# A change to a kernel

A Trainium2 kernel in Tile. Each change is traced through the code before it is run; then its result is given, and at the end why.

## The inputs

From the reference program:

~~~python
D_MODEL = 1024
BATCH = 1
SEQ = 1024
DEPTH = 2
A_HEADS = 4
A_KEY_DIM = 128
A_VAL_DIM = 128
A_KEY_WIDTH = A_HEADS * A_KEY_DIM
A_WIDTH = A_HEADS * A_VAL_DIM
HGRN_CHUNK = 64
B_WIDTH = D_MODEL - A_WIDTH
B_BLOCKS = 8
B_BLOCK_DIM = B_WIDTH // B_BLOCKS
B_CONV = 4
RG_C = 8.0
C_HEADS = 16
C_HEAD_DIM = D_MODEL // C_HEADS
Q_BLOCK = 128
D_FF = 2816
FFN_CONV = 3
EPS = 1e-6
N_EVEN = (DEPTH + 1) // 2
N_ODD = DEPTH // 2
EVEN_SIZES = (A_KEY_WIDTH, A_KEY_WIDTH, A_WIDTH, A_WIDTH, B_WIDTH, B_WIDTH)
EVEN_IN = sum(EVEN_SIZES)
ODD_SIZES = (D_MODEL, D_MODEL, D_MODEL, C_HEADS)
ODD_IN = sum(ODD_SIZES)
kernel_name = 'hybrid_hgrn2_rglru_fox_convffn'
_drawn_inputs = setup_inputs
def setup_inputs(seed: int = 0) -> dict:
    key = jax.random.key(seed)
    ks = jax.random.split(key, 20)
    f32 = jnp.float32
    nrm = jax.random.normal
    a0 = jax.random.uniform(ks[11], (N_EVEN, B_WIDTH), f32, 0.9 ** (1.0 / RG_C), 0.999 ** (1.0 / RG_C))
    return {
        'x': nrm(ks[0], (BATCH, SEQ, D_MODEL), f32),
        'norm_gains': 1.0 + 0.1 * nrm(ks[1], (DEPTH, 4, D_MODEL), f32),
        'even_w_in': nrm(ks[2], (N_EVEN, D_MODEL, EVEN_IN), f32) * D_MODEL ** -0.5,
        'hgrn_lb_logits': 0.1 * nrm(ks[3], (DEPTH + 1, A_KEY_WIDTH), f32),
        'hgrn_norm': 1.0 + 0.1 * nrm(ks[4], (N_EVEN, A_WIDTH), f32),
        'rg_conv_w': nrm(ks[5], (N_EVEN, B_CONV, B_WIDTH), f32) * B_CONV ** -0.5,
        'rg_conv_b': 0.01 * nrm(ks[6], (N_EVEN, B_WIDTH), f32),
        'rg_wa': nrm(ks[7], (N_EVEN, B_BLOCKS, B_BLOCK_DIM, B_BLOCK_DIM), f32) * B_BLOCK_DIM ** -0.5,
        'rg_ba': 0.01 * nrm(ks[8], (N_EVEN, B_WIDTH), f32),
        'rg_wx': nrm(ks[9], (N_EVEN, B_BLOCKS, B_BLOCK_DIM, B_BLOCK_DIM), f32) * B_BLOCK_DIM ** -0.5,
        'rg_bx': 0.01 * nrm(ks[10], (N_EVEN, B_WIDTH), f32),
        'rg_lambda': jnp.log(a0) - jnp.log1p(-a0),
        'even_w_out': nrm(ks[12], (N_EVEN, A_WIDTH + B_WIDTH, D_MODEL), f32) * (A_WIDTH + B_WIDTH) ** -0.5,
        'odd_w_in': nrm(ks[13], (N_ODD, D_MODEL, ODD_IN), f32) * D_MODEL ** -0.5,
        'fox_f_bias': jax.random.uniform(ks[14], (N_ODD, C_HEADS), f32, 1.0, 5.0),
        'odd_w_out': nrm(ks[15], (N_ODD, D_MODEL, D_MODEL), f32) * D_MODEL ** -0.5,
        'ffn_w_up': nrm(ks[16], (DEPTH, D_MODEL, 2 * D_FF), f32) * D_MODEL ** -0.5,
        'ffn_conv_w': nrm(ks[17], (DEPTH, FFN_CONV, 2 * D_FF), f32) * FFN_CONV ** -0.5,
        'ffn_conv_b': 0.01 * nrm(ks[18], (DEPTH, 2 * D_FF), f32),
        'ffn_w_down': nrm(ks[19], (DEPTH, D_FF, D_MODEL), f32) * D_FF ** -0.5,
    }
def setup_inputs(seed=0):
    import zlib
    import numpy as np
    out = dict(_drawn_inputs(seed))
    spreads = {}
    factors = {'hgrn_lb_logits': 8.0, 'rg_ba': 34.946, 'rg_bx': 25.755, 'ffn_conv_b': 4.76}
    for name, (base, spread) in spreads.items():
        noise = np.random.default_rng([zlib.crc32(name.encode()), seed]).standard_normal(out[name].shape)
        drawn = base * np.exp(spread * noise) if base else spread * noise
        out[name] = __import__('jax').numpy.asarray(drawn.astype(out[name].dtype))
    for name, factor in factors.items():
        out[name] = (out[name] * factor).astype(out[name].dtype)
    return out
~~~

## The kernel

This version passes the check below. Parts that the changes do not touch are left out, as marked.

~~~python
from contextlib import ExitStack
import concourse.bass as bass
import concourse.tile as tile
from concourse import mybir
from concourse.masks import make_identity
from concourse._compat import with_exitstack
F32 = mybir.dt.float32
F32R = mybir.dt.float32r
I32 = mybir.dt.int32
BF16 = mybir.dt.bfloat16
U8 = mybir.dt.uint8
AF = mybir.ActivationFunctionType
ALU = mybir.AluOpType
AX = mybir.AxisListType
PSUM = bass.MemoryType.PSUM
DRAM = bass.MemoryType.DRAM
P = 128
D = 1024
T = 1024
KT = D // P
HT = 512
NH = T // HT
DFF = 2816
FT = DFF // P
EPS = 1e-6
NEG = -3.0e38
NSLOT = 23
NHALF = 11
KEY_STEPS, SCORE_STEPS, GATE_STEPS, MIX_STEPS, OUT_STEPS = 26, 8, 14, 20, 20
NORM_STEPS, DOWN_NORM_STEPS, TURN_STEPS = (36, 46), (32, 42), 2
ROOT, SPREAD = (5, 4), (7, 7)
PASSES = ((0, 1), (2, 3)), ((0, 1), (2,), (3,))
@with_exitstack
def hybrid_kernel(
    ctx: ExitStack,
    tc: tile.TileContext,
    x: bass.AP,
    x_cols: bass.AP,
    gains: bass.AP,
    gain_cols: bass.AP,
    vecs: bass.AP,
    conv: bass.AP,
    fox_bias: bass.AP,
    w_first: bass.AP,
    w_mix: bass.AP,
    w_gates: bass.AP,
    w_out0: bass.AP,
    w_qkv: bass.AP,
    w_forget: bass.AP,
    w_out1: bass.AP,
    w_up: bass.AP,
    w_down: bass.AP,
    out: bass.AP,
):
    nc = tc.nc
    act, dve, pe, pool = nc.scalar, nc.vector, nc.tensor, nc.gpsimd
    const = ctx.enter_context(tc.tile_pool(name="const", bufs=1))
    dram = ctx.enter_context(tc.tile_pool(name="dram", bufs=1, space=DRAM))
    hpool = ctx.enter_context(tc.tile_pool(name="hpool", bufs=4))
    spool = ctx.enter_context(tc.tile_pool(name="spool", bufs=NSLOT))
    mpool = ctx.enter_context(tc.tile_pool(name="mpool", bufs=NHALF))
    rawp = ctx.enter_context(tc.tile_pool(name="rawp", bufs=3))
    wp = ctx.enter_context(tc.tile_pool(name="wp", bufs=4))
    small = ctx.enter_context(tc.tile_pool(name="small", bufs=3))
    psp = ctx.enter_context(tc.tile_pool(name="psp", bufs=2, space=PSUM))
    low = [False]
    def slot(name, shape=(P, D), dt=F32):
        return spool.tile(list(shape), dt, tag="s4", name=name)
    def half_slot(name, shape=(P, HT), dt=F32):
        return mpool.tile(list(shape), dt, tag="s2", name=name)
    def bank(name):
        return psp.tile([P, HT], F32, tag="b4", name=name, bufs=4)
    def pj():
        return psp.tile([P, HT], F32, tag="pj", name="pj")
    def tr():
        return psp.tile([P, 4, P], F32, tag="tr", name="tr")
    x_rows = [x[0, t * P : (t + 1) * P, :] for t in range(8)]
    out_rows = [out[0, t * P : (t + 1) * P, :] for t in range(8)]
    mids = [
        [dram.tile([P, D], F32, tag=f"mid{i}_{t}", name=f"mid{i}_{t}") for t in range(8)]
        for i in range(3)
    ]
    ident = const.tile([P, P], F32, name="ident")
    make_identity(nc, ident)
    later = []
    def after(n, fn):
        later.append([n, fn])
    def run_later(force=False):
        for it in later:
            it[0] -= 1
        while later:
            due = [it for it in later if force or it[0] <= 0]
            if not due:
                break
            for it in due:
                later.remove(it)
                it[1]()
    def rsqrt(v, n, tagp):
        y = small.tile([P, n], F32, tag=f"ry{n}", name=f"ry_{tagp}")
        c = small.tile([P, n], F32, tag=f"rc{n}", name=f"rc_{tagp}")
        dve.tensor_scalar(
            out=y.bitcast(I32), in0=v.bitcast(I32), scalar1=-0.5, scalar2=float(0x5F3759DF),
            op0=ALU.mult, op1=ALU.add,
        )
        for _ in range(3):
            dve.tensor_tensor(out=c, in0=y, in1=y, op=ALU.mult)
            dve.scalar_tensor_tensor(out=c, in0=c, scalar=-0.5, in1=v, op0=ALU.mult, op1=ALU.mult)
            dve.scalar_tensor_tensor(out=y, in0=c, scalar=1.5, in1=y, op0=ALU.add, op1=ALU.mult)
        return y
    def log1p_into(o, e, tmp, tmp2):
        dve.tensor_scalar(out=tmp, in0=e, scalar1=2.0, scalar2=None, op0=ALU.add)
        dve.reciprocal(out=tmp, in_=tmp)
        dve.tensor_tensor(out=tmp, in0=tmp, in1=e, op=ALU.mult)
        dve.tensor_tensor(out=tmp2, in0=tmp, in1=tmp, op=ALU.mult)
        dve.tensor_scalar(out=o, in0=tmp2, scalar1=1.0 / 15.0, scalar2=None, op0=ALU.mult)
        for n in (13, 11, 9, 7, 5, 3):
            dve.scalar_tensor_tensor(out=o, in0=o, scalar=1.0 / n, in1=tmp2, op0=ALU.add, op1=ALU.mult)
        dve.scalar_tensor_tensor(out=o, in0=o, scalar=1.0, in1=tmp, op0=ALU.add, op1=ALU.mult)
    def load_split(src, a, alloc=None):
        b = HT // a
        raw = rawp.tile([P, a, b], F32, tag="raw", name="raw")
        nc.sync.dma_start(out=raw, in_=src)
        if alloc is None:
            hl = wp.tile([P, 2, a, b], F32R, tag="hl", name="hl")
        else:
            hl = alloc([P, 2, a, b])
        act.copy(hl[:, 0], raw)
        (pool if low[0] else dve).tensor_tensor(out=hl[:, 1], in0=raw, in1=hl[:, 0].bitcast(F32), op=ALU.subtract)
        return hl
    def split(hi, lo, src):
        act.copy(hi, src)
        dve.tensor_tensor(out=lo, in0=src, in1=hi.bitcast(F32), op=ALU.subtract)
    def mm3(o, wh, wl, xh, xl, start, stop):
        pe.matmul(o, wh, xh, start=start, stop=False)
        pe.matmul(o, wh, xl, start=False, stop=False)
        pe.matmul(o, wl, xh, start=False, stop=stop)
    def load_cols(w, alloc=None):
        return [load_split(w[i].rearrange("p (k c) -> p k c", k=4), 4, alloc) for i in range(2)]
    def proj_steps(o, wt, h, half):
        hh, hl = h[half]
        for k in range(KT):
            w = wt[k // 4]
            mm3(o, w[:, 0, k % 4], w[:, 1, k % 4], hh[:, k, :], hl[:, k, :], k == 0, k == KT - 1)
            yield
    def proj_cols(o, wt, h, half):
        for _ in proj_steps(o, wt, h, half):
            run_later()
    def new_half(i):
        return tuple(hpool.tile([P, KT, HT], F32R, tag="hT", name=f"h{s}{i}") for s in "hl")
    def new_h():
        return [new_half(i) for i in range(NH)]
    def gain_bcast(l, i):
        gs = []
        for n in range(2):
            g = half_slot(f"gain{l}{i}")
            nc.gpsimd.dma_start(out=g, in_=gains[l, i, n * HT : (n + 1) * HT].partition_broadcast(P))
            gs.append(g)
        return gs
    def root(a, b):
        nv, y, c = (small.tile([P, 1], F32, tag=f"r{t}", name=f"r{t}") for t in "vyc")
        dve.tensor_scalar(out=a, in0=a, scalar1=D * EPS, scalar2=None, op0=ALU.add)
        dve.tensor_scalar(out=nv, in0=b, scalar1=a, scalar2=-0.5 / D, op0=ALU.add, op1=ALU.mult)
        dve.tensor_scalar(
            out=y.bitcast(I32), in0=nv.bitcast(I32), scalar1=-0.5, scalar2=float(0x5F3759DF - 2**30 - 2**22),
            op0=ALU.mult, op1=ALU.add,
        )
        for _ in range(3):
            dve.tensor_scalar(out=c, in0=y, scalar1=y, scalar2=nv, op0=ALU.mult, op1=ALU.mult)
            dve.scalar_tensor_tensor(out=y, in0=c, scalar=1.5, in1=y, op0=ALU.add, op1=ALU.mult)
        return y
    def moments(n, parts):
        if n == 1:
            return root(*parts)
        ss = small.tile([P, n], F32, tag=f"m{n}", name="ss")
        srcs = parts if isinstance(parts, list) else [parts]
        if len(srcs) == 2:
            dve.tensor_tensor(out=ss, in0=srcs[0], in1=srcs[1], op=ALU.add)
            dve.tensor_scalar(out=ss, in0=ss, scalar1=1.0 / D, scalar2=EPS, op0=ALU.mult, op1=ALU.add)
        else:
            dve.tensor_scalar(out=ss, in0=srcs[0], scalar1=1.0 / D, scalar2=EPS, op0=ALU.mult, op1=ALU.add)
        return rsqrt(ss, n, "m")
    def norm_rows(xts, g, spare=None):
        n = len(xts)
        ss = small.tile([P, n], F32, tag=f"ss{n}", name="ss")
        hts = []
        for i in range(n):
            ht = spare[i] if spare else slot("ht")
            act.activation(out=ht, in_=xts[i], func=AF.Square, accum_out=ss[:, i : i + 1])
            hts.append(ht)
# ... lines 190 to 197 left out
        return hts
    def turns(ts, hts, h):
        def turn(t, ht, q):
            hh, hl = h[t // 4]
            c0 = (t % 4) * P
            tp = tr()
            for k in range(4):
                pe.transpose(tp[:, k, :], ht[:, (4 * q + k) * P : (4 * q + k + 1) * P], ident)
            split(hh[:, 4 * q : 4 * q + 4, c0 : c0 + P], hl[:, 4 * q : 4 * q + 4, c0 : c0 + P], tp)
        return [lambda t=t, ht=ht, q=q: turn(t, ht, q) for t, ht in zip(ts, hts) for q in range(2)]
    def turn_later(ts, hts, h, n):
        for i, fn in enumerate(turns(ts, hts, h)):
            after(n + TURN_STEPS * i, fn)
    def pre_norm(ts, xts, g, h):
        hts = norm_rows(xts, g)
        turn_later(ts, hts, h, NORM_STEPS[ts[0] // 2 % 2])
    def tok_proj(half, tiles, wsrc, xsrc, gpost, dst, tail, early, passes=((0, 1, 2, 3),), beside=None, part=None, kept={}, primed=None):
        nk = len(tiles)
        ss0 = small.tile([P, 4], F32, tag="ss0", name="ss0")
        ss1 = small.tile([P, 4], F32, tag="ss1", name="ss1")
        def product(nh, acc, ks):
            for k in ks:
                w = kept[k] if nh and k in kept else load_split(wsrc(k, nh), 1)
                if beside and nh == 0:
                    beside(k)
                at = tiles[k]
                for tt, o in acc.items():
                    ah = at[:, 0, tt * P : (tt + 1) * P]
                    al = at[:, 1, tt * P : (tt + 1) * P]
                    mm3(o, ah, al, w[:, 0, 0], w[:, 1, 0], k == ks[0], k == ks[-1])
                    run_later()
        acc = {tt: bank("dn") for tt in range(4)}
        product(0, acc, range(nk))
# ... lines 231 to 235 left out
        def squares(tts):
            for tt in tts:
                y1[tt] = slot("y1")
                if part:
                    dve.tensor_tensor(out=y1[tt][:, :HT], in0=acc[tt], in1=part[tt], op=ALU.add)
                    acc[tt] = y1[tt][:, :HT]
                junk = half_slot("junk") if len(tts) == 1 else y1[tt][:, HT:]
                act.activation(out=junk, in_=acc[tt], func=AF.Square, accum_out=ss1[:, tt : tt + 1])
        def gains(tts):
            for tt in tts:
                dve.tensor_tensor(out=y1[tt][:, HT:], in0=acc[tt], in1=gpost[1], op=ALU.mult)
        def load_res(tt):
            xt = slot("xt")
            nc.sync.dma_start(out=xt, in_=xsrc[4 * half + tt])
            return xt
        res, rest = {}, []
        for ps in passes:
            if part:
                acc = dict(enumerate([pj(), pj()] + [tr().rearrange("p a b -> p (a b)") for _ in range(2)]))
                product(1, acc, [nk - 1])
            else:
                acc = {tt: bank("dn") for tt in ps}
                product(1, acc, sorted(range(nk), key=lambda k: (k + 0.5 if k < len(kept) else (k - len(kept) + 0.7) * nk / (nk - len(kept)))))
            if early:
                squares(ps)
                if primed and ps == passes[-1]:
                    primed()
                if primed:
                    res = {tt: load_res(tt) for tt in ps}
                gains(ps)
            for n in range(0, len(ps), 2):
                tts = ps[n : n + 2]
                xts, spare = [], []
                last = len(tts) == 1
                if not early:
                    squares(tts)
                if last:
                    gains(tts)
                cols = slice(tts[0], tts[-1] + 1)
                rs = moments(len(tts), [ss0[:, cols], ss1[:, cols]])
                if not early and not last:
                    gains(tts)
                for i, tt in enumerate(tts):
                    xt = res.pop(tt) if tt in res else load_res(tt)
                    y, r = y1[tt], rs[:, i : i + 1]
                    for cs, src in ((slice(0, HT), y0[tt]), (slice(HT, D), y[:, HT:])):
                        dve.scalar_tensor_tensor(
                            out=y[:, cs], in0=src, scalar=r, in1=xt[:, cs], op0=ALU.mult, op1=ALU.add
                        )
                    if len(tts) == 1:
                        nc.scalar.dma_start(out=dst[4 * half + tt][:, :HT], in_=y[:, :HT])
                        nc.sync.dma_start(out=dst[4 * half + tt][:, HT:], in_=y[:, HT:])
                    else:
                        nc.sync.dma_start(out=dst[4 * half + tt], in_=y)
                    xts.append(y)
# ... lines 291 to 295 left out
    def tail_to(hn, g):
        return lambda ts, xts, _: pre_norm(ts, xts, g, hn)
    def ffn(l, h, xsrc, dst, tail, primed=None):
        gpost = gain_bcast(l, 3)
        cw = cws[l]
        for half in range(NH):
# ... lines 302 to 335 left out
            if half == 0:
                tok_proj(half, acts, wsrc, xsrc, gpost, dst, tail, True)
                continue
            nroom = 4 if l else 2
            room = [hpool.tile([P, 4, 2, 1, HT], F32R, tag="hT", name="wk") for _ in range(nroom)]
            kept = {}
            def keep(k):
                if k < 4 * nroom:
                    kept[k] = load_split(wsrc(k, 1), 1, lambda shape: room[k // 4][:, k % 4])
            tok_proj(half, acts, wsrc, xsrc, gpost, dst, tail, l == 0, passes=PASSES[l], beside=keep, kept=kept, primed=primed)
    fgc = const.tile([P, 3, 4], F32, name="fgc")
    hvec = const.tile([P, 16], F32, name="hvec")
    vec = const.tile([P, 48], F32, name="vec")
    gcol = const.tile([P, KT], F32, name="gcol")
    sph = const.tile([P, 4], F32, name="sph")
    spn = const.tile([P, 4], F32, name="spn")
    cws = [const.tile([P, 4, 2 * FT], F32, name=f"cw{l}") for l in range(2)]
    ones = const.tile([P, P], F32, name="ones")
    fb = const.tile([16, 1], F32, name="fb")
    halo = const.tile([P, 2 * FT, 2], F32, name="halo")
    rh = const.tile([P, 4, 3], F32, name="rh")
    mask = const.tile([P, 4, P], U8, name="mask")
    cmask = const.tile([P, P], U8, name="cmask")
    negs = const.tile([P, P], F32, name="negs")
# ... lines 360 to 362 left out
    def mixer_vectors():
        lbv = vec[:, 0:12].rearrange("p (r h) -> p r h", r=3)
        mx = small.tile([P, 4], F32, tag="mx", name="mx", bufs=1)
        dve.tensor_tensor(out=mx, in0=lbv[:, 0], in1=lbv[:, 1], op=ALU.max)
        dve.tensor_tensor(out=mx, in0=mx, in1=lbv[:, 2], op=ALU.max)
        ex = small.tile([P, 3, 4], F32, tag="ex", name="ex", bufs=1)
        for i in range(3):
            dve.tensor_tensor(out=ex[:, i], in0=lbv[:, i], in1=mx, op=ALU.subtract)
        act.activation(out=ex, in_=ex, func=AF.Exp)
        dve.tensor_tensor(out=mx, in0=ex[:, 0], in1=ex[:, 1], op=ALU.add)
        dve.tensor_tensor(out=mx, in0=mx, in1=ex[:, 2], op=ALU.add)
        dve.reciprocal(out=mx, in_=mx)
        dve.tensor_tensor(out=mx, in0=ex[:, 0], in1=mx, op=ALU.mult)
        for i, (a, b) in enumerate(((0.5, 0.5), (-0.5, 0.5), (0.5, -0.5))):
            dve.tensor_scalar(out=fgc[:, i], in0=mx, scalar1=a, scalar2=b, op0=ALU.mult, op1=ALU.add)
        for dst, src in ((hg, vec[:, 12:16]), (rba, vec[:, 36:40]), (rbx, vec[:, 40:44])):
            dve.tensor_scalar(out=dst, in0=src, scalar1=0.5, scalar2=None, op0=ALU.mult)
    def decay_vectors():
        lam = vec[:, 44:48]
        e = small.tile([P, 4], F32, tag="se", name="se", bufs=1)
        a1 = small.tile([P, 4], F32, tag="sa", name="sa", bufs=1)
        a2 = small.tile([P, 4], F32, tag="sb", name="sb", bufs=1)
        dve.scalar_tensor_tensor(out=e, in0=lam, scalar=-1.0, in1=lam, op0=ALU.mult, op1=ALU.min)
        act.activation(out=e, in_=e, func=AF.Exp)
        log1p_into(sph, e, a1, a2)
        dve.tensor_scalar(out=a1, in0=lam, scalar1=-1.0, scalar2=0.0, op0=ALU.mult, op1=ALU.max)
        dve.scalar_tensor_tensor(out=sph, in0=sph, scalar=2.0, in1=a1, op0=ALU.mult, op1=ALU.add)
        dve.tensor_scalar(out=sph, in0=sph, scalar1=4.0, scalar2=None, op0=ALU.mult)
        dve.tensor_scalar(out=spn, in0=sph, scalar1=-1.0, scalar2=None, op0=ALU.mult)
# ... lines 392 to 394 left out
    def masks():
        mtmp = half_slot("mtmp", (P, 2, 64))
        pool.memset(mtmp, 1.0)
        pool.affine_select(
            out=mtmp, in_=mtmp, pattern=[[64, 2], [1, 64]], compare_op=ALU.is_ge, fill=0.0,
            base=0, channel_multiplier=-1,
        )
        pool.affine_select(
            out=mtmp, in_=mtmp, pattern=[[-64, 2], [0, 64]], compare_op=ALU.is_ge, fill=0.0,
            base=0, channel_multiplier=1,
        )
        for i in range(4):
            dve.tensor_copy(mask[:, i, :], mtmp.rearrange("p a b -> p (a b)"))
        for z in scz:
            pool.memset(z, 0.0)
    vals = [[slot("v", (P, 2, HT)) for _ in range(2)] for _ in range(NH)]
    def value(hd, half, i):
        return vals[half][i // 2][:, i % 2, hd * P : (hd + 1) * P]
    def hgrn_blocks(hd):
        tiles = {}
        c0, c1, n1 = (fgc[:, i, hd : hd + 1] for i in range(3))
        prev = [None]
        def both(nm):
            if nm not in tiles:
                tiles[nm] = slot(nm, (P, NH, HT))
            return tiles[nm]
        def forget(half, o):
            fg = both("fg")[:, half]
            scaled(fg, o, half)
            act.activation(out=fg, in_=fg, func=AF.Tanh, scale=0.5)
            if half:
                decays()
        def decays():
# ... lines 428 to 441 left out
            def turn(half):
                kT = tr()
                for i in range(4):
                    pe.transpose(kT[:, i, :], both("kh")[:, half, i * P : (i + 1) * P], ident)
                act.copy(both("kt")[:, half], kT.rearrange("p a b -> p (a b)"))
            for half in range(NH):
                after(KEY_STEPS + 2 * half, lambda half=half: turn(half))
        def query(half, o):
            q, y = both("q")[:, half], half_slot("s")
            scaled(y, o, half)
            act.activation(out=q, in_=y, func=AF.Tanh, scale=0.5)
            dve.scalar_tensor_tensor(out=q, in0=q, scalar=1.0, in1=y, op0=ALU.add, op1=ALU.mult)
            dve.scalar_tensor_tensor(out=q, in0=q, scalar=0.5, in1=both("fg")[:, half], op0=ALU.mult, op1=ALU.mult)
        def gate(half, o):
            sg = both("sg")[:, half]
            scaled(sg, o, half)
            act.activation(out=sg, in_=sg, func=AF.Tanh, scale=0.5)
            after(SCORE_STEPS, lambda: scores(half))
        def scores(half):
            fg, k1, q, kt = (both(nm)[:, half] for nm in ("fg", "k1", "q", "kt"))
# ... lines 462 to 476 left out
            for n in range(8):
# ... lines 478 to 482 left out
                if prev[0] is None:
                    dve.tensor_copy(s, u)
                else:
                    dve.scalar_tensor_tensor(
                        out=s, in0=prev[0], scalar=fg[:, 64 * n + 63 : 64 * n + 64], in1=u,
                        op0=ALU.mult, op1=ALU.add,
                    )
                prev[0] = s
            after(8, lambda: combine(half, states))
        def combine(half, states):
            q, sg, sc = both("q")[:, half], both("sg")[:, half], scz[half]
# ... lines 494 to 507 left out
            ss = small.tile([P, 4], F32, tag="ss4", name="ss4")
# ... lines 509 to 512 left out
            def finish():
# ... lines 514 to 524 left out
                )
            after(OUT_STEPS, finish)
        return [(4 + hd, forget), (hd, query), (12 + hd, gate)]
    hs = {}
    def rg_x(c):
        cc = slice(c, c + 1)
        bdw = const.tile([P, 2, P], F32, tag="bdw", name="bdw")
        nc.gpsimd.dma_start(out=bdw, in_=w_gates[c].rearrange("p (a b) -> p a b", a=2))
        xfs, gas, gxs, ws = (slot(n, (P, NH, HT)) for n in ("xf", "ga", "gx", "w"))
        def conv(half, o):
            xf, y = xfs[:, half], half_slot("s")
# ... lines 536 to 548 left out
            if not half:
                dve.tensor_copy(rh[:, c, :], o[:, HT - 3 :])
            after(GATE_STEPS, lambda: gates(half))
        def gates(half):
            for gts, w, bias in ((gas, bdw[:, 0], rba), (gxs, bdw[:, 1], rbx)):
# ... lines 554 to 556 left out
            if not half:
                return
            ra, ix, a, w = (t.rearrange("p h c -> p (h c)") for t in (gas, gxs, xfs, ws))
            dve.scalar_tensor_tensor(out=ix, in0=ix, scalar=1.0, in1=a, op0=ALU.add, op1=ALU.mult)
            act.activation(out=a, in_=ra, func=AF.Exp, scale=spn[:, cc], bias=spn[:, cc])
# ... lines 562 to 566 left out
            dve.tensor_tensor_scan(ix, a, w, 0.0, ALU.mult, ALU.add)
            hs[c] = gxs
        return [(16 + c, conv)]
    def rg_y(c):
        def gelu(half, o):
            gy = half_slot("s")
            scaled(gy, o, half)
            act.activation(out=gy, in_=gy, func=AF.Gelu_apprx_tanh)
            def finish():
                dve.tensor_tensor(out=gy, in0=gy, in1=hs[c][:, half], op=ALU.mult)
                m = mix[4 + c][half] = slot("mix", (P, 2, HT), F32R)
                split(m[:, 0], m[:, 1], gy)
            after(MIX_STEPS, finish)
        return [(20 + c, gelu)]
    def block(evac, halves, wt, new=pj):
        for half in halves:
            o = new()
            for _ in proj_steps(o, wt, h, half):
                run_later()
            evac(half, o)
    rb = slot("rb", (P, NH, HT))
    def scaled(y, o, half):
        dve.tensor_tensor(out=y, in0=o, in1=rb[:, half], op=ALU.mult)
    def load_x(half, k, acc):
        xr = half_slot("xr")
        nc.sync.dma_start(out=xr, in_=x_cols[k * P : (k + 1) * P, half * HT : (half + 1) * HT])
        hh, hl = h[half]
        g = gcol[:, k : k + 1]
        act.mul(hh[:, k, :], xr, g)
        dve.scalar_tensor_tensor(
            out=hl[:, k, :], in0=xr, scalar=g, in1=hh[:, k, :].bitcast(F32), op0=ALU.mult, op1=ALU.subtract
        )
        if k == 0:
            act.activation(out=acc, in_=xr, func=AF.Square)
            return
        act.activation(out=xr, in_=xr, func=AF.Square)
        (dve if half else pool).tensor_tensor(out=acc, in0=acc, in1=xr, op=ALU.add)
    def root_squares(half, acc):
        st = tr()
        for t in range(4):
            pe.matmul(st[:, t, 0:2], acc[:, t * P : (t + 1) * P], ones[:, 0:2], start=True, stop=True)
        ss = small.tile([P, 4], F32, tag="rx", name="rx")
        dve.tensor_scalar(out=ss, in0=st[:, :, 0], scalar1=1.0 / D, scalar2=EPS, op0=ALU.mult, op1=ALU.add)
        rs = rsqrt(ss, 4, "x")
        for t in range(4):
            dve.tensor_scalar(
                out=acc[:, t * P : (t + 1) * P], in0=ident, scalar1=rs[:, t : t + 1], scalar2=None, op0=ALU.mult
            )
        def spread():
            o = tr().rearrange("p a b -> p (a b)")
            pe.matmul(o, ones, acc, start=True, stop=True)
            act.copy(rb[:, half], o)
        return rs, spread
    nc.scalar.dma_start(out=gcol, in_=gain_cols)
    pool.memset(ones, 1.0)
    rst = half_slot("rst", (P, HT), BF16)
    pool.memset(rst, 1.0)
    pool.memset(rst.rearrange("p (n c) -> p n c", c=64)[:, :, 0:1], 0.0)
    order = [(hgrn_blocks, hd) for hd in range(4)]
    order += [(fn, c) for c in range(4) for fn in (rg_x, rg_y)]
    with tc.manual_schedule(engines={nc.tensor.engine, nc.sync.engine}):
        accs = [half_slot("acc") for _ in range(NH)]
        ws = []
        for k in range(KT):
            ws.append(load_split(w_first[k].unsqueeze(1), 1, lambda s: slot("w0", s, F32R)))
            load_x(0, k, accs[0])
        nc.sync.dma_start(out=vec, in_=vecs)
        for half in range(NH):
            outs = [pj() if half and t < 2 else bank("py") for t in range(4)]
            hh, hl = h[half]
            for k in range(KT):
                for t, o in enumerate(outs):
                    xh, xl = (a[:, k, t * P : (t + 1) * P] for a in (hh, hl))
                    mm3(o, xh, xl, ws[k][:, 0, 0], ws[k][:, 1, 0], k == 0, k == KT - 1)
                if k == ROOT[half]:
                    rs, spread = root_squares(half, accs[half])
                    if not half:
                        for k2 in range(KT):
                            load_x(1, k2, accs[1])
                if k == SPREAD[half]:
                    spread()
            if SPREAD[half] == 8:
                spread()
            if not half:
                mixer_vectors()
                masks()
            for t, o in enumerate(outs):
                act.mul(vals[half][t // 2][:, t % 2], o, rs[:, t : t + 1])
        for fn, i in order:
            if fn is hgrn_blocks and i == 1:
                for l in range(2):
                    nc.gpsimd.dma_start(out=cws[l], in_=conv[l].rearrange("p (j f) -> p j f", j=4))
                nc.gpsimd.dma_start(out=fb, in_=fox_bias)
                decay_vectors()
            for col, evac in fn(i):
                block(evac, range(NH), load_cols(w_mix[col]), (lambda: bank("py")) if fn is rg_y or evac.__name__ == "query" else pj)
        run_later(True)
    manual = ExitStack()
    manual.enter_context(tc.manual_schedule(engines={nc.tensor.engine}))
    h2 = new_h()
    gpost = gain_bcast(0, 1)
    tail = tail_to(h2, gain_bcast(0, 2))
    for half in range(NH):
        tok_proj(
            half, [mix[k][half] for k in range(8)],
            lambda k, nh: w_out0[k * P : (k + 1) * P, nh * HT : (nh + 1) * HT].unsqueeze(1),
            x_rows, gpost, mids[0], tail, half == 0,
        )
    h3 = [new_half(0)]
    od = [[dram.tile([P, HT], F32, tag=f"od{j}_{i}", name=f"od{j}_{i}") for i in range(NH)] for j in range(8)]
    qa = dram.tile([16, 4, T], F32, tag="qa", name="qa")
    ka = dram.tile([16, 4, T], F32, tag="ka", name="ka")
    zd = dram.tile([16, T], F32, tag="zd", name="zd")
    gs = {}
    def gate_setup():
        segs = slot("segs", (P, 8, P))
        gs["seg"] = [segs[:, i, :] for i in range(8)]
        gs["crs"] = slot("crs", (P, 5, P), F32R)
        pfx = gs["seg"][6]
        prefix = pfx.rearrange("p (a b) -> p a b", b=8)
        wf = gs["wf"] = slot("wf", (P, KT, P), F32R)
        wr = rawp.tile([P, KT, 16], F32, tag="raw", name="wfr")
        nc.sync.dma_start(out=wr, in_=w_forget.rearrange("p (k c) -> p k c", k=KT))
        pool.memset(wf.bitcast(F32), 0.0)
        split(wf[:, :, 0:16], wf[:, :, 32:48], wr)
        pool.memset(prefix, 1.0)
        pool.affine_select(
            out=prefix, in_=prefix, pattern=[[8, 16], [1, 8]], compare_op=ALU.is_gt, fill=0.0,
            base=0, channel_multiplier=-1,
        )
        pool.affine_select(
            out=prefix, in_=prefix, pattern=[[-8, 16], [0, 8]], compare_op=ALU.is_ge, fill=0.0,
            base=0, channel_multiplier=1,
        )
        onr = gs["crs"][:, 4, :]
        pool.tensor_copy(onr, ones)
        for dst, r0 in ((qa, 0), (ka, 2)):
            for i in range(2):
                nc.sync.dma_start(out=dst[:, r0 + i, :].rearrange("h (s c) -> h s c", c=P), in_=onr.bitcast(F32))
    def gate_logits(half):
        wf = gs["wf"]
        o = pj()
        hh, hl = h3[half]
        for k in range(KT):
            pe.matmul(o, wf[:, k, :], hh[:, k, :], start=(k == 0), stop=False)
            pe.matmul(o, wf[:, k, :], hl[:, k, :], start=False, stop=(k == KT - 1))
        zt = half_slot("zt", (16, HT))
        act.copy(zt, o[32:48, :])
        dve.scalar_tensor_tensor(out=zt, in0=o[0:16, :], scalar=fb, in1=zt, op0=ALU.add, op1=ALU.add)
        nc.sync.dma_start(out=zd[:, half * HT : (half + 1) * HT], in_=zt)
    def gate_sums():
        z, e, s1, s2, ls = gs["seg"][:5]
        nc.sync.dma_start(out=z, in_=zd.rearrange("h (s c) -> (h s) c", c=P))
        dve.scalar_tensor_tensor(out=e, in0=z, scalar=-1.0, in1=z, op0=ALU.mult, op1=ALU.min)
        act.activation(out=e, in_=e, func=AF.Exp)
        log1p_into(ls, e, s1, s2)
        dve.tensor_scalar(out=z, in0=z, scalar1=0.0, scalar2=None, op0=ALU.min)
        dve.scalar_tensor_tensor(out=ls, in0=ls, scalar=-2.0, in1=z, op0=ALU.mult, op1=ALU.add)
        dve.tensor_tensor_scan(s1, ones, ls, 0.0, ALU.mult, ALU.add)
    def gate_rows():
# ... lines 727 to 729 left out
        offs = small.tile([P, 1], F32, tag="offs", name="offs", bufs=1)
        dve.tensor_copy(offs, off[:, 1:2])
        for n, (sign, dst, r0) in enumerate(((1.0, qa, 2), (-1.0, ka, 0))):
            dve.tensor_scalar(out=c, in0=s1, scalar1=offs, scalar2=sign, op0=ALU.add, op1=ALU.mult)
            split(crs[:, 2 * n], crs[:, 2 * n + 1], c)
# ... lines 735 to 745 left out
    bufs = {}
    def qkv_slots(par, nm):
        if (par, nm) not in bufs:
            if nm == "v":
                bufs[par, nm] = [slot("v", (P, 8, P), F32R) for _ in range(2)]
            else:
                bufs[par, nm] = [[slot(f"{nm}{n}", (P, T), F32R) for _ in range(2)] for n in range(2)]
        return bufs[par, nm]
    MINE = [slice(0, 64), slice(64, 128)]
    def evac_q(j, half, o):
        cs = slice(half * HT, (half + 1) * HT)
        q1, q2 = proj[j]["q"]
        for i in range(2):
            mine, oth = MINE[i], MINE[1 - i]
            act.mul(q1[i][mine, cs], o[mine, :], 0.125)
            nc.sync.dma_start(out=q1[i][oth, cs].bitcast(F32), in_=q1[i][mine, cs].bitcast(F32))
            dve.scalar_tensor_tensor(
                out=q2[i][0:64, cs], in0=o[mine, :], scalar=0.125,
                in1=q1[i][mine, cs].bitcast(F32), op0=ALU.mult, op1=ALU.subtract,
            )
    def evac_k(j, half, o):
        cs = slice(half * HT, (half + 1) * HT)
        k1, k2 = proj[j]["k"]
        for i in range(2):
            mine, oth = MINE[i], MINE[1 - i]
            act.copy(k1[i][mine, cs], o[mine, :])
            nc.sync.dma_start(out=k2[i][0:64, cs].bitcast(F32), in_=k1[i][mine, cs].bitcast(F32))
            dve.tensor_tensor(
                out=k1[i][oth, cs], in0=o[mine, :], in1=k1[i][mine, cs].bitcast(F32), op=ALU.subtract
            )
    def evac_v(j, half, o):
# ... lines 777 to 779 left out
        def finish():
            t = tr() if j == 7 else pj().rearrange("p (a b) -> p a b", b=P)
            for i in range(4):
                pe.transpose(t[:, i, :], vT[:, i * P : (i + 1) * P], ident)
            kb = slice(4 * half, 4 * half + 4)
            for i in range(2):
                mine, oth = MINE[i], MINE[1 - i]
                split(vs[i][:, kb, mine], vs[i][:, kb, oth], t[:, :, mine])
            if half:
                proj[j]["ready"] = True
        after(4, finish)
    EVAC = {"q": evac_q, "k": evac_k, "v": evac_v}
    COL = {"q": 0, "k": 8, "v": 16}
    def project(j, order):
        pr = proj[j] = {"ready": False, "scores": False}
        ws = {}
        def fetch(nm):
            alloc = None
            if j == 0 and nm == "v":
                alloc = lambda shape: slot("w0", shape, F32R)
            ws[nm] = load_cols(w_qkv[COL[nm] + j], alloc)
            pr[nm] = qkv_slots(j % 2, nm)
        if j == 0:
# ... lines 803 to 805 left out
        for nm, half in order:
            if nm not in ws:
                fetch(nm)
            o = bank("pr") if j == 0 and nm == "q" else pj()
            for _ in proj_steps(o, ws[nm], h3, half):
                run_later()
                yield
            EVAC[nm](j, half, o)
            if nm == "k" and half:
                pr["scores"] = True
                if j:
                    aug(j)
    def aug(j):
        for nm, src in (("q", qa), ("k", ka)):
            for i in range(2):
                nc.sync.dma_start(out=proj[j][nm][1][i][64:68, :].bitcast(F32), in_=src[2 * j + i])
    GORD = [(0, 0), (1, 3), (0, 1), (1, 2), (1, 1), (0, 2), (1, 0), (0, 3)]
    GLAST = [(0, 0), (1, 1), (1, 0), (0, 1), (1, 3), (0, 2), (1, 2), (0, 3)]
    LOOK, LOOKLAST = 3, 6
    def attention():
        groups = [(j, i, g4) for j in range(8) for i, g4 in (GORD if j < 7 else GLAST)]
        units, pieces = [], []
        for gi, (j, i, g4) in enumerate(groups):
            first = len(units)
            units += [(gi, u) for u in range(g4 + 1)]
            for b in (2 * g4, 2 * g4 + 1):
                for c0 in range(0, (b + 1) * P, HT):
                    pieces.append([first - (LOOK if j < 7 else LOOKLAST), gi, b, c0])
        nxt, cnt = 10**9, 0
        for pc in reversed(pieces):
            st_ = min(pc[0], nxt)
            if st_ == nxt and cnt == 2:
                st_ -= 1
            cnt = cnt + 1 if st_ == nxt else 1
            nxt = pc[0] = st_
        prs = [{} for _ in groups]
        outs = {}
        pend = []
        def score(gi, b, c0):
            j, i, g4 = groups[gi]
            q1, q2 = (proj[j]["q"][n][i] for n in range(2))
            k1, k2 = (proj[j]["k"][n][i] for n in range(2))
# ... lines 848 to 850 left out
            if c0 == 0:
                st["nm"] = small.tile([P, 2], F32, tag="nm", name="nm", bufs=6)
                st["sm"] = small.tile([P, 2], F32, tag="sm", name="sm", bufs=6)
                st["p"] = slot("pl") if b >= 4 else half_slot("ps")
            nm, sm, p = st["nm"], st["sm"], st["p"]
            n = min(HT, nk - c0)
# ... lines 857 to 861 left out
                dve.copy_predicated(lg[:, n - P : n], cmask, negs)
            x0 = c0 // HT
            dve.tensor_reduce(
                out=nm[:, x0 : x0 + 1], in_=lg[:, :n], axis=AX.X, op=ALU.max, negate=True
            )
            lgs = st["lgs"]
            lgs.append((lg, n, cs))
            if c0 + n < nk:
                return
            if len(lgs) == 2:
                dve.tensor_tensor(out=nm[:, 0:1], in0=nm[:, 0:1], in1=nm[:, 1:2], op=ALU.min)
            for x0, (lg, n, cs) in enumerate(lgs):
                act.activation(
                    out=p[:, cs], in_=lg[:, :n], func=AF.Exp, bias=nm[:, 0:1], accum_out=sm[:, x0 : x0 + 1]
                )
            if len(lgs) == 2:
                dve.tensor_tensor(out=sm[:, 0:1], in0=sm[:, 0:1], in1=sm[:, 1:2], op=ALU.add)
            dve.reciprocal(out=sm[:, 0:1], in_=sm[:, 0:1])
            dve.tensor_scalar(out=p[:, :nk], in0=p[:, :nk], scalar1=sm[:, 0:1], scalar2=None, op0=ALU.mult)
        def turn_unit(gi, u):
            j, i, g4 = groups[gi]
            pr = [prs[gi][2 * g4 + e2]["p"] for e2 in range(2)]
            last = u == g4
            t = tr().rearrange("p a b -> p (a b)")
            kb = 2 * u
            for e2 in range(2):
                pe.transpose(t[:, e2 * P : e2 * P + P], pr[e2][:, kb * P : kb * P + P], ident)
            n = 256
            for e2 in ((1,) if last else (0, 1)):
                pe.transpose(t[:, n : n + P], pr[e2][:, kb * P + P : kb * P + 2 * P], ident)
                n += P
            pt = [half_slot("pt", (P, HT), F32R) for _ in range(2)]
            split(pt[0][:, :n], pt[1][:, :n], t[:, :n])
            return gi, u, pt, n
        def weigh_unit(gi, u, pt, n):
            j, i, g4 = groups[gi]
            v = proj[j]["v"][i]
            mine, oth = MINE[i], MINE[1 - i]
            last = u == g4
            kb = 2 * u
            if u == 0:
                outs[gi] = bank("o")[:, :256]
            o = outs[gi]
            for s in range(2):
                pe.matmul(
                    o, v[:, kb, :], pt[s][:, 0:256], start=(u == 0 and s == 0), stop=False,
                    skip_group_check=True,
                )
            oc = o[:, 128:256] if last else o
            for s in range(2):
                pe.matmul(
                    oc, v[:, kb + 1, :], pt[s][:, 256:n], start=False, stop=(last and s == 1),
                    skip_group_check=True,
                )
            if last:
                ot = half_slot("ot", (P, 256))
                act.copy(ot[mine, :], o[oth, :])
                dve.tensor_tensor(out=ot[mine, :], in0=o[mine, :], in1=ot[mine, :], op=ALU.add)
                c0 = 256 * (g4 % 2)
                nc.sync.dma_start(out=od[j][g4 // 2][mine, c0 : c0 + 256], in_=ot[mine, :])
        at = 0
        for n in range(len(units) + 1):
            while at < len(pieces) and pieces[at][0] <= n:
                _, gi, b, c0 = pieces[at]
                at += 1
                yield groups[gi][0], "s", n
                score(gi, b, c0)
            if n < len(units):
                yield groups[units[n][0]][0], "t", n
                pend.append(turn_unit(*units[n]))
            if len(pend) == 2 or n == len(units):
                yield groups[pend[0][0]][0], "w", n
                weigh_unit(*pend.pop(0))
    ms = [[None] * 8 for _ in range(NH)]
    part = []
    EARLY = 2
    def load_mix(half, j):
        m = ms[half][j] = slot("m1", (P, 2, HT), F32R)
        oj = rawp.tile([P, HT], F32, tag="raw", name="oj")
        nc.sync.dma_start(out=oj, in_=od[j][half])
        act.copy(m[:, 0], oj)
        pool.tensor_tensor(out=m[:, 1], in0=oj, in1=m[:, 0].bitcast(F32), op=ALU.subtract)
    def out1(k, nh):
        return w_out1[k * P : (k + 1) * P, nh * HT : (nh + 1) * HT].unsqueeze(1)
    def early_out():
        turns = [(t0, k) for t0 in (0, 2) for k in range(7)]
        ready = []
        def fetch():
            t0, k = turns[len(ready)]
            if t0 == 0:
                load_mix(0, k)
            ready.append(load_split(out1(k, 1), 1))
        for _ in range(EARLY):
            fetch()
        for n, (t0, k) in enumerate(turns):
            if k == 0:
                acc = [pj() for _ in range(2)]
            if len(ready) < len(turns):
                fetch()
            w, m = ready[n], ms[0][k]
            for i in range(2):
                ah, al = (m[:, e, (t0 + i) * P : (t0 + i + 1) * P] for e in range(2))
                mm3(acc[i], ah, al, w[:, 0, 0], w[:, 1, 0], k == 0, k == 6)
                yield
            if k == 6:
                y = slot("part", (P, 2, HT))
                for i in range(2):
                    act.copy(y[:, i], acc[i])
                    part.append(y[:, i])
    def fill():
        for j in range(1, 8):
            yield from project(j, [(nm, half) for nm in "qkv" for half in range(NH)])
        for _ in early_out():
            run_later()
            yield
    filler = fill()
    done = [0]
    def more(n=1):
        for _ in range(n):
            if next(filler, 0) == 0:
                return False
            done[0] += 1
        return True
    first = project(0, [(nm, half) for half in range(NH) for nm in "qkv"])
    g3 = gain_bcast(1, 0)
    def tail_attention(ts, xts, spare):
        hts = norm_rows(xts, g3, spare)
        if ts[0] < 4:
            turn_later(ts, hts, h3, DOWN_NORM_STEPS[ts[0] // 2])
            return None
        def turn():
            if ts[0] == 4:
                low[0] = True
                gate_setup()
                h3.append(new_half(1))
            ahead, between = ((6, 2), (10, 0))[ts[0] // 6]
            for _ in range(ahead):
                next(first)
            for fn in turns(ts, hts, h3):
                fn()
                for _ in range(between):
                    next(first)
            if ts[0] == 6:
                gate_logits(0)
        return turn
    ffn(0, h2, mids[0], mids[1], tail_attention, lambda: next(first))
    gate_logits(1)
    gate_sums()
    for _ in first:
        pass
    run_later(True)
    gate_rows()
    aug(0)
    more(12)
    first_turn = True
    credit, rate, cur = 0.0, 0.0, -1
    for j, kind, n in attention():
        pos = n - 20 * (n // 20)
        if n // 20 > cur:
            cur = n // 20
            rate = max((48 * (cur + 1) if cur < 7 else 374) - done[0], 0) / 54.0
        credit += rate if pos < 17 else (0.75 if cur < 7 else rate)
        while credit >= 1.0:
            credit -= 1.0
            more()
        if kind == 't' and first_turn:
            first_turn = False
            more(6)
        while j not in proj or not proj[j]["ready" if kind == "w" else "scores"]:
            if not more():
                break
    while more():
        pass
    run_later(True)
    low[0] = False
    h4 = new_h()
    gpost = gain_bcast(1, 1)
    tail = tail_to(h4, gain_bcast(1, 2))
    load_mix(0, 7)
    for half in range(NH):
        tok_proj(
            half, ms[half], out1, mids[1], gpost, mids[2], tail, half == 0,
            beside=(lambda k: load_mix(1, k)) if half == 0 else None,
            part=part if half == 0 else None,
        )
    ffn(1, h4, mids[2], out_rows, lambda *_: None)
    manual.close()
_INS = [
    "x", "x_cols", "gains", "gain_cols", "vecs", "conv", "fox_bias", "w_first", "w_mix", "w_gates", "w_out0", "w_qkv",
    "w_forget", "w_out1", "w_up", "w_down",
]
_OUTS = [((1, 1024, 1024), "float32")]
def _layout(inputs):
    import numpy as np
    a = {k: np.asarray(v) for k, v in inputs.items()}
    x = a["x"]
    w0, w1, up = a["even_w_in"][0], a["odd_w_in"][0], a["ffn_w_up"]
    def blocks(w):
        lead, n = w.shape[:-2], w.shape[-1]
        w = w.reshape(*lead, 2, 4, P, n // P, P)
        d = len(lead)
        return w.transpose(*range(d), d + 3, d, d + 2, d + 1, d + 4).reshape(*lead, n // P, 2, P, 4 * P)
    rows = [
        a["hgrn_lb_logits"], a["hgrn_norm"], a["rg_conv_w"][0], a["rg_conv_b"], a["rg_ba"], a["rg_bx"],
        a["rg_lambda"],
    ]
    gates = np.zeros((4, P, 2, P), x.dtype)
    for n, w in enumerate((a["rg_wa"][0], a["rg_wx"][0])):
        for i in range(8):
            r = slice(64 * (i % 2), 64 * (i % 2) + 64)
            gates[i // 2, r, n, r] = w[i]
    conv = np.concatenate([a["ffn_conv_w"], a["ffn_conv_b"][:, None]], 1)
    return {
        "x": x,
        "x_cols": x[0].T,
        "gains": a["norm_gains"],
        "gain_cols": a["norm_gains"][0, 0].reshape(KT, P).T,
        "vecs": np.concatenate([r.reshape(-1, P) for r in rows]).T,
        "conv": conv.reshape(2, 4, 2 * FT, P).transpose(0, 3, 1, 2).reshape(2, P, 8 * FT),
        "fox_bias": a["fox_f_bias"].T,
        "w_first": w0[:, 2 * HT : 3 * HT].reshape(KT, P, HT),
        "w_mix": blocks(w0),
        "w_gates": gates.reshape(4, P, 2 * P),
        "w_out0": a["even_w_out"][0],
        "w_qkv": blocks(w1[:, : 3 * D]),
        "w_forget": w1[:, 3 * D :].reshape(KT, P, 16).transpose(1, 0, 2).reshape(P, KT * 16),
        "w_out1": a["odd_w_out"][0],
        "w_up": blocks(up),
        "w_down": a["ffn_w_down"],
    }
def kernel(**inputs):
# ... lines 1093 to 1100 left out
    for name in _INS:
        a = _np.ascontiguousarray(laid[name])
        arrays[f"in_{name}_dram"] = a
        args.append(nc.dram_tensor(f"in_{name}_dram", a.shape, _mybir.dt.from_np(a.dtype), kind="ExternalInput").ap())
    for i, (shape, dtype) in enumerate(_OUTS):
        dt = _mybir.dt.from_np(_np.dtype(dtype))
        args.append(nc.dram_tensor(f"out_{i}_dram", shape, dt, kind="ExternalOutput").ap())
    with _tile.TileContext(nc) as tc:
        hybrid_kernel(tc, *args)
    r = _run(nc, [arrays], core_ids=[0])
    got = tuple(r.results[0][f"out_{i}_dram"] for i in range(len(_OUTS)))
    return got[0]
~~~

## The check

Each version is built for the chip and then run in the instruction-level simulator with its race detector on. The run must end, and the outputs must be finite and agree with the reference within bounds. A version can fail by a data race, a semaphore race, a deadlock, NaN or inf, wrong values, a read of memory that it has not written, or a refusal by the build. The simulator fills memory that was never written with NaN and refuses most reads of bytes that still belong to an earlier tile. Tile gives a tile its slot at its first write; tiles of one tag take their slots in the order in which the code first writes them, while other ready work may be reordered; a deadlock over slots is found when the kernel is built.

## Change 1, to the kernel above

~~~diff
--- before.py
+++ after.py
@@ -28,7 +28,9 @@
 NHALF = 11
 KEY_STEPS, SCORE_STEPS, GATE_STEPS, MIX_STEPS, OUT_STEPS = 26, 8, 14, 20, 20
 NORM_STEPS, DOWN_NORM_STEPS, TURN_STEPS = (36, 46), (32, 42), 2
-ROOT, SPREAD = (5, 4), (7, 7)
+ROOT, SPREAD = (4, 9), (24, 14)
+VORDER = [(k, range(4)) for k in range(KT)], [(k, ts) for ts in ((0, 1), (2, 3)) for k in range(KT)]
+LAG = 4
 PASSES = ((0, 1), (2, 3)), ((0, 1), (2,), (3,))
 @with_exitstack
 def hybrid_kernel(
@@ -634,19 +636,17 @@
         for half in range(NH):
             outs = [pj() if half and t < 2 else bank("py") for t in range(4)]
             hh, hl = h[half]
-            for k in range(KT):
-                for t, o in enumerate(outs):
+            for n, (k, ts) in enumerate(VORDER[half]):
+                for t in ts:
                     xh, xl = (a[:, k, t * P : (t + 1) * P] for a in (hh, hl))
-                    mm3(o, xh, xl, ws[k][:, 0, 0], ws[k][:, 1, 0], k == 0, k == KT - 1)
-                if k == ROOT[half]:
+                    mm3(outs[t], xh, xl, ws[k][:, 0, 0], ws[k][:, 1, 0], k == 0, k == KT - 1)
+                    run_later()
+                if n == ROOT[half]:
                     rs, spread = root_squares(half, accs[half])
                     if not half:
                         for k2 in range(KT):
                             load_x(1, k2, accs[1])
-                if k == SPREAD[half]:
-                    spread()
-            if SPREAD[half] == 8:
-                spread()
+                    after(SPREAD[half], spread)
             if not half:
                 mixer_vectors()
                 masks()
@@ -929,7 +929,7 @@
             if n < len(units):
                 yield groups[units[n][0]][0], "t", n
                 pend.append(turn_unit(*units[n]))
-            if len(pend) == 2 or n == len(units):
+            while len(pend) == LAG or (n == len(units) and pend):
                 yield groups[pend[0][0]][0], "w", n
                 weigh_unit(*pend.pop(0))
     ms = [[None] * 8 for _ in range(NH)]
@@ -1019,7 +1019,7 @@
         pos = n - 20 * (n // 20)
         if n // 20 > cur:
             cur = n // 20
-            rate = max((48 * (cur + 1) if cur < 7 else 374) - done[0], 0) / 54.0
+            rate = max((48 * (cur + 1) if cur < 7 else 374) - done[0], 0) / 60
         credit += rate if pos < 17 else (0.75 if cur < 7 else rate)
         while credit >= 1.0:
             credit -= 1.0
~~~

### Trace

1. The diff, hunk by hunk.
   - Constants: `ROOT` becomes (4, 9) and `SPREAD` (24, 14). `VORDER` and `LAG = 4` are new.
   - Value projection: matmul order in half 1, `run_later()` after every `mm3`, and `spread` queued with `after`. It touches tags `b4`, `pj`, `tr`, `accs` (tag `s2`) and `rb` (tag `s4`).
   - `attention`: `pend` drains at 4 entries instead of 2. It touches `pt` (tag `s2`, 11 slots), `tr` (2 banks) and the `o` bank.
   - Driver: the divisor 54.0 becomes 60, which only changes where filler steps fall.

2. Value loop, half 0. `VORDER[0]` has 8 entries of four t, so the matmul order is unchanged. At n=4 `root_squares(0, accs[0])` runs; every `load_x(0, k)` was issued earlier, so acc is complete. `after(24, spread)` follows. Entries n=5..7 give 12 calls to `run_later`, and half 1 gives 12 more with two t per entry, so `spread` fires at the end of n=5 in half 1. Its closure holds the parameters `half=0` and `acc`, so the loop variable moving to 1 does not alter it.

3. Half 1. `VORDER[1]` runs t=0,1 over k=0..7 and then t=2,3 over k=0..7. Each t has its own bank, starts at k=0 and stops at k=7, so the sums stay whole. The root comes at n=9, and `load_x(1, ·)` was issued back in half 0. `after(14, spread)` gets 12 calls from n=10..15 and two from the first `block`, `forget` half 0. Is `rb[:, 1]` written before it is read? The first reader of it is `scaled` in `forget` half 1, one block later. `rb[:, 0]` was written in half 1, before `forget` half 0 reads it after its 8 steps. Both orders hold.

4. Could longer-lived `accs[0]` exhaust `s2` here? Live tiles are `rst`, two accs, `mtmp`, two `scz` and the rotating `xr`, whose readers are ACT, DVE and Pool only. Eleven slots leave at least five for `xr`. The `tr` order is st0, o0, st1, o1 with two banks, each evacuated by ACT or DVE without needing later PE work. The new names `n` and `ts` are rebound before any use. This hunk closes.

5. `pend` drain. `while len(pend) == LAG or (n == len(units) and pend)`: after turn n the entry n-3 is weighed, and at the end all are drained. Units of one group stay in order, so `start` on u==0 and `last` remain right. Up to two or more groups may be open, each with its own `o` bank allocated at weigh time, so no `o` bank is held longer. Values are unaffected. The remaining question is slots: each entry holds two `pt` of tag `s2`.

6. Who else holds `s2` in attention? `st["p"] = slot("pl") if b >= 4 else half_slot("ps")`: groups with g4 of 0 or 1 take two `ps` each, live from `score` until the group's last `turn_unit`. `ot` is brief, and `vT`'s allocation line is left out, so it is not counted.

7. Piece times around j=7, relative to unit 140, its first. `GLAST` gives first units (0,0):0, (1,1):1, (1,0):3, (0,1):4, (1,3):6. Subtracting `LOOKLAST = 6` gives -6, -5, -3, -2, 0. The reversed pass allows two pieces per unit: (1,3) lands on 0,0,-1,-1; (0,1) on -2,-2; (1,0) on -3,-3; (1,1) on -5,-5; (0,0) on -6,-6. Their last turns are at 0, 2, 3 and 5 for (0,0), (1,1), (1,0), (0,1). So at n=-2, after its scores, eight `ps` are live, and none is released before turn 0.

8. For comparison, the earlier part of each j: with `LOOK = 3` the `ps` count is two, or four at n=11 for an instant. With eight `pt` that is at most 10 at the `pt` writes. That place fits.

9. Old code at n=-2. PE order is fixed by `manual_schedule(engines={nc.tensor.engine})`: turn -2, weigh -3, turn -1, weigh -2. The `pt` of -2 can wait for weigh -3, which depends on nothing newer. Need: 8 `ps` + 2 `pt` = 10 of 11. That explains why `NHALF = 11` suffices there.

10. New code at n=-2. PE order is turn -2, weigh -5, turn -1, weigh -4, turn 0, weigh -3. First writes of tag `s2` follow code order, so the eight `ps` (the last pair scored at n=-2, before turn -2) and the `pt` of -3 precede the `pt` of -2. Can PE run ahead to release something? Weigh -5 and weigh -4 can run, leaving only the two `pt` of -3. Held: 8 + 2 = 10. The hi tile of -2 takes the 11th slot by `act.copy`. The lo tile, written by `dve.tensor_tensor(out=lo, in0=src, ...)`, needs a 12th.

11. What could free that 12th slot? The `pt` of -3 is freed by weigh -3, after turn 0 in PE order. A `ps` pair of (0,0) is freed by turn 0 itself. Turn 0 needs a `tr` bank. Tag `tr` has two: one holds turn -1, and its split writes `pt` of -1, which come later in the first-write order; the other holds turn -2, whose lo subtraction still reads `t`. That subtraction is the blocked instruction. The cycle is: lo of -2 waits for a slot, the slot waits for turn 0 or weigh -3, and turn 0 waits for the bank that lo of -2 must read. An unfinished `vT` would only tighten it.

12. Does any unseen line break the cycle? The left-out parts of `score` could only add holders of `s2`; the last `ps` readers are the printed transposes. The driver's rate change moves filler matmuls only and cannot release `pt` or `ps`. Engines run independent streams joined by semaphores, as the Trainium skill states, and PE order is fixed by `manual_schedule(engines={nc.tensor.engine})`, so nothing else lets PE skip past turn 0.

13. Weighing. The value-projection hunk looks sound in order and values; the rate change is harmless. The `LAG = 4` hunk needs 12 `s2` slots of 11 at the transition to the last head pair, with the release behind the blocked write on every schedule that keeps code-order first writes. The expected failure is a slot deadlock found at build.

Verdict before the run: it deadlocks (chance of passing: 6 in 100).

### Result

The version deadlocked.

~~~text
DeadlockException: Deadlock detected!
Tile hl_15151 (needed by I-15152, InstTensorCopy from kernel.py::129) is waiting for a slot of tag 'hl' (without tag= or offset=, a tile's tag is its name) of pool 'wp' (bufs=4); all of that tag's slots are held by hl_15041, hl_15051, hl_15063, hl_15110.
Tile pt_15018 (needed by I-15020, InstTensorTensor from kernel.py::134) is waiting for a slot of tag 's2' of pool 'mpool' (bufs=11); all of that tag's slots are held by ps_14867, ps_14881, ps_14917, ps_14931, ps_14989, ps_15003, pt_14947, pt_14948, pt_14973, pt_14974, pt_15017.
Tile pj_15055 (needed by I-15080, InstMatmult from kernel.py::136) is waiting for a slot of tag 'pj' (without tag= or offset=, a tile's tag is its name) of pool 'psp' (bufs=2); all of that tag's slots are held by pj_14903, pj_15054.
If the tiles on a line above must be live at the same time, raise bufs= for their tag or give some of them another tag.
  line 1108, in kernel: with _tile.TileContext(nc) as tc:
~~~

## Trying a fix

Step 10 names the hunk, but the message places the fault one unit earlier. Tag `s2` holds six `ps`, full `pt` pairs 14947/14948 and 14973/14974, and the hi tile `pt_15017`; lo `pt_15018` is the twelfth of 11. By the piece times of step 7 these are the pairs of (0,0), (1,1), (1,0) and units -5, -4, -3. With `LAG = 4`, weigh -5 follows turn -2. PE stops earlier: I-15080 waits for `pj`, where `pj_14903` is likely the last value projection, its `vT` queued behind `pt_15018`. A repair can weigh sooner while the `ps` crowd. The window from the first `ps` scores of pair 7 to their last turn, -6 to 5, suffices; raising `NHALF` would spend 2 KiB per partition of a nearly full SBUF.

~~~diff
--- before.py
+++ after.py
@@ -930,5 +930,6 @@
                 yield groups[units[n][0]][0], "t", n
                 pend.append(turn_unit(*units[n]))
-            while len(pend) == LAG or (n == len(units) and pend):
+            lag = 2 if -LOOKLAST <= n - (len(units) - 20) < LOOKLAST else LAG
+            while len(pend) >= lag or (n == len(units) and pend):
                 yield groups[pend[0][0]][0], "w", n
                 weigh_unit(*pend.pop(0))
~~~

Inside the window one unit stays pending, so unit -3 needs 6 + 2 slots and unit -2 needs 8 + 2, leaving one for a likely `vT`. Outside it `LAG` stays 4. The burst of weighs at -6 adds filler yields and shifts `vT` slightly; its `tr` bank should still be free. Unit -5 is weighed at -4, ahead of the likely `load_mix(0, 6)`. The fit at 11 is tight. Chance of passing: 77 in 100.

The patched version passed the check.

The patched version passed, so holding the queue at two around the last head pair cures the fault for the check; it was not run on a chip. The fit was not measured, and the `vT` and `pj_14903` reading is a guess at left-out lines. The patch gives up the depth of `LAG` for 12 of 160 units. The value-loop hunk and the divisor 60 stay in.

## Why change 1 failed

The deciding rule is the slot rule for a tile's first write: tag `s2` of `mpool` hands out `bufs=11` slots in code order, so a later tile cannot pass a blocked one, and PE must reach the releasing `weigh_unit` without it. Before the change, `if len(pend) == 2` left one unit pending after each turn, so the `ps` scored ahead under `LOOKLAST = 6` still fitted.

On a chip. The build stops while the instructions are being ordered, so no program exists and nothing reaches a chip.

The trace in hindsight. Step 6 and the `LAG` count in step 13 decided it: `ps` and `pt` share `s2`, and 12 slots are needed of 11.

Step 10 puts the stop at -2, one unit late. Its "Weigh -5 and weigh -4 can run" is false in the reported state: both older `pt` pairs are still held.

Step 11's cycle through "the bank that lo of -2 must read" is not the reported one. No `tr` wait is listed; PE waits for a `pj` bank. If the guess about `pj_14903` holds, "An unfinished `vT` would only tighten it" is too weak: the wait of `vT` is what keeps that bank held.

Step 12's "cannot release `pt` or `ps`" does not follow from moving filler matmuls only: the filler ahead of a `weigh_unit` must run before PE can release its `pt`, and a `pj` matmul is where PE stands. The patched version keeps the divisor 60 and passes, so 60 does not prevent a pass once the queue is shortened there.

The value-loop hunk of steps 2 to 4 is also kept in the patched version, which supports those steps.

To carry over. When a change deepens a software queue, count at each step every tile of the shared tag, the other users' lookahead included. Then follow the in-order engine to the instruction that frees a slot, with the filler matmuls before it and the banks they wait for.
